# A change to a kernel

A Trainium2 kernel in raw Bass. Each change is traced through the code before it is run; then its result is given, and at the end why.

## The inputs

From the reference program:

~~~python
D_MODEL = 2048
BATCH = 1
SEQ = 256
DEPTH = 2
CHUNK = 64
N_META = 16
N_MIXERS = 2
N_MLA = (DEPTH + N_MIXERS - 1) // N_MIXERS
N_LRU = DEPTH // N_MIXERS
MLA_HEADS = 16
Q_LORA = 512
KV_LORA = 512
QK_NOPE = 128
QK_ROPE = 64
V_HEAD = 128
ROPE_THETA = 10000.0
Q_BLOCK = 128
D_RNN = D_MODEL
RNN_BLOCKS = 16
RNN_BW = D_RNN // RNN_BLOCKS
CONV_W = 4
LRU_C = 8.0
D_FF = -(-8 * D_MODEL // (3 * 256)) * 256
RMS_EPS = 1e-6
NEG_BIG = -1e30
HEAD_DIM = 64
HALF_DIM = HEAD_DIM // 2
N_MIXERS_2 = 4
N_HEADS_PER_MIXER = 8
MIX_WIDTH = N_MIXERS_2 * N_HEADS_PER_MIXER * HEAD_DIM
IN_COLS = 4 * MIX_WIDTH + N_HEADS_PER_MIXER
N_QK_NORMED = 3
DILATED_SEGMENTS = ((128, 1), (512, 4), (2048, 16))
MOBA_BLOCK = 256
MOBA_TOPK = 3
MOBA_Q_CHUNK = 64
NEG = -1e30
SCALE = HEAD_DIM ** -0.5
_drawn_inputs = setup_inputs
def setup_inputs(seed=0):
    out = dict(first_inputs(seed))
    for name, value in second_inputs(seed + 1).items():
        if name != "x":
            out[name + "_2"] = value
    return out
def setup_inputs(seed=0):
    import zlib
    import numpy as np
    out = dict(_drawn_inputs(seed))
    spreads = {}
    factors = {'norm_mix': 4.079,
     'mla_q_norm': 8.0,
     'mla_kv_norm': 8.0,
     'lru_b_gate_a': 8.0,
     'lru_b_gate_x': 8.0,
     'norm_gain_2': 4.891,
     'q_norm_gain_2': 8.0,
     'k_norm_gain_2': 8.0}
    for name, (base, spread) in spreads.items():
        noise = np.random.default_rng([zlib.crc32(name.encode()), seed]).standard_normal(out[name].shape)
        drawn = base * np.exp(spread * noise) if base else spread * noise
        out[name] = __import__('jax').numpy.asarray(drawn.astype(out[name].dtype))
    for name, factor in factors.items():
        out[name] = (out[name] * factor).astype(out[name].dtype)
    return out
~~~

## The kernel

This version passes the check below. Parts that the changes do not touch are left out, as marked.

~~~python
from contextlib import ExitStack
import concourse.bass as bass
import numpy as np
from concourse import mybir
F32 = mybir.dt.float32
F32R = mybir.dt.float32r
ALU = mybir.AluOpType
ACT = mybir.ActivationFunctionType
X = mybir.AxisListType.X
P = 128
D = 2048
KD = D // P
# ... lines 13 to 22 left out
NOPE = 128
ROPE = 64
QK = NOPE + ROPE
VH = 128
MLA_SCALE = QK ** -0.5
# ... lines 28 to 35 left out
RAW = 4
SLOT = 11 * 256
# ... lines 38 to 93 left out
def build(nc, xT, vecs, tables, wf, mla_w_in, mla_w_uq, mla_w_ukv, mla_w_o, lru_w_in, lru_y_gates,
# ... lines 95 to 97 left out
    with ExitStack() as ctx:
        sems = {}
        def sem(name):
            sems[name] = ctx.enter_context(nc.semaphore(name))
            return sems[name]
# ... lines 103 to 107 left out
        raw = sb("raw", [P, RAW, SLOT])
        w_hi = sb("w_hi", [P, 2, SLOT], F32R)
        w_lo = sb("w_lo", [P, 2, SLOT], F32R)
# ... lines 111 to 117 left out
        with ExitStack() as s:
# ... lines 119 to 129 left out
            kn = sb("kn", [P, 2, T], F32, s)
# ... lines 131 to 169 left out
            st2 = sb("st2", [P, 3, 8], F32, s)
            lf = sb("lf", [P, 3, 16], F32, s)
            lf_wide = sb("lf_wide", [P, 2, P], F32, s)
            cum_rows = xn[:, 3, 0:SEQ]
            acc_gained = xn[:, 0:2, 0:SEQ]
            r_final = xn[:, 0, 0:SEQ]
            eps_r2 = xn[:, 2, 0:SEQ]
            r_tok = sb("r_tok", [P, 2, 8], F32, s)
            cq = sb("cq", [P, 2, 8], F32, s)
        ps = ctx.enter_context(nc.psum_tensor("ps", [P, 8, 512], F32))
        def tb(name, rows=slice(0, P)):
            a, b = TC[name]
            return tab[rows, a:b]
        def vc(name, i=0, n=1):
            if isinstance(i, int):
                return vec[:, VC[name] + i:VC[name] + i + n]
# ... lines 186 to 193 stand in the diff
        hi_made = sem("hi_made")
        lo_made = sem("lo_made")
        slot_done = sem("slot_done")
        pair_free = [sem("pair0_free"), sem("pair1_free")]
        tables_in = sem("tables_in")
        ones_made = sem("ones_made")
        vecs_in = sem("vecs_in")
        x_in = [sem(f"x_in{i}") for i in range(4)]
        wf_in = sem("wf_in")
        sq_made = sem("sq_made")
        acc_made = sem("acc_made")
        ss_made = sem("ss_made")
        ln_made = sem("ln_made")
        rstd_made = sem("rstd_made")
        xn_made = sem("xn_made")
        xhi_made = sem("xhi_made")
# ... lines 210 to 308 left out
        def after(place, turns, slots=4, blocks=1):
            return Place(place.n + turns * slots, place.p[0] + turns * blocks, place.p[1] + turns * blocks)
        IN = Place(0, 0, 0)
        HEAD = Place(9, 3, 2)
        WO = after(HEAD, HEADS, 2, 1)
# ... lines 314 to 322 left out
        def up_place(f, half):
            return after(FFN[f], half * (FT + 4))
        def down_place(f, half):
            return after(up_place(f, half), FT)
# ... lines 327 to 342 left out
        R_MADE = (N_FIN.n0, N_NEXT.n0 - 1)
        LN_MADE = (N_FIN.n0 + 2, N_NEXT.n0 + 1)
        def unit_kind(u):
            m = u // 2
            return m, m != 1, m in (0, 2)
        def before(u, what):
            return sum((unit_kind(i)[1], unit_kind(i)[2], unit_kind(i)[0] == 1)[what] for i in range(u))
        NORMED, ROTATED, STICK = 0, 1, 2
        PER_LAYER = [before(UNITS, i) for i in range(3)]
        def cols(w, k0, kn, col, n=256):
            v = w.rearrange("(k p) n -> p k n", p=P)[:, k0:k0 + kn, :]
            return v[:, :, col:col + n] if isinstance(col, int) else v[:, :, bass.ds(col, n)]
        def slot_view(t, i, kn, n):
            return t[:, i, 0:kn * n].rearrange("p (k n) -> p k n", k=kn)
        def chunk_at(t, c):
            return t[:, c, :] if isinstance(c, int) else t[:, bass.ds(c, 1), :].rearrange("p o t -> p (o t)")
# ... lines 359 to 364 stand in the diff
            def load(n, rn, src, kn, width, first=False):
                if not first:
                    sp.wait_ge(lo_made, n - RAW + 1 + 4 * rn)
                sp.dma_start(slot_view(raw, n % RAW, kn, width), src).then_inc(landed[n % RAW], 16)
            def latents(t):
                for i in range(4):
                    load(4 * t + i, 0, cols(mla_w_in, 8 * (i // 2), 8, 512 * t + 256 * (i % 2)), 8, 256)
            xv = xT.rearrange("(k p) t -> p k t", p=P)
            def tokens_in(i):
                sp.dma_start(h[:, 4 * i:4 * i + 4, :], xv[:, 4 * i:4 * i + 4, :]).then_inc(x_in[i], 16)
            tokens_in(0)
            sp.dma_start(vec[:], vecs).then_inc(vecs_in, 16)
            sp.dma_start(slot_view(raw, 0, 8, 256)[:, 0:4, :], cols(mla_w_in, 0, 4, 0)).then_inc(first_in, 16)
            sp.dma_start(slot_view(raw, 0, 8, 256)[:, 4:8, :], cols(mla_w_in, 4, 4, 0)).then_inc(landed[0], 16)
            tokens_in(1)
            load(1, 0, cols(mla_w_in, 0, 8, 256), 8, 256, True)
# ... lines 381 to 387 left out
            with sp.Fori(0, HEADS // 2) as r:
                for i in range(2):
                    load(HEAD.n + 2 * i, r, cols(mla_w_uq, 0, 4, (2 * r + i) * QK, QK), 4, QK)
                    load(HEAD.n + 2 * i + 1, r, cols(mla_w_ukv, 0, 4, (2 * r + i) * 256, 256), 4, 256)
# ... lines 392 to 395 left out
            def ffn(f):
                for half in range(2):
                    with sp.Fori(0, FT) as r:
                        for i in range(4):
                            load(up_place(f, half).n + i, r,
                                 cols(ffn_w_gu[f], 8 * (i // 2), 8, FF * (i % 2) + FH * half + 256 * r), 8, 256)
                    with sp.Fori(0, 4) as r:
                        for i in range(4):
                            load(down_place(f, half).n + i, r,
                                 cols(ffn_w_down[f], KH * half + 11 * (i // 2), 11, 512 * r + 256 * (i % 2)), 11, 256)
            square(WO, mla_w_o)
            ffn(0)
            with sp.Fori(0, 4) as r:
# ... lines 409 to 412 left out
                for x in range(2):
                    load(LRU.n + 6 + x, LRT * r,
                         lru_y_gates[:, bass.ds(2 * r + x, 1), :], 1, WG)
            for half in range(2):
                for i in range(4):
                    load(LWO.n + 4 * half + i, 0, cols(lru_w_o, 8 * half, 8, 256 * i), 8, 256)
# ... lines 419 to 428 left out
            for layer in range(2):
                unit_slots(layer, 0, 0)
                if layer == 0:
                    sp.wait_ge(slot_done, B2.n)
# ... lines 433 to 435 left out
                    for part in range(2):
                        unit_slots(layer, u, part)
                with sp.Fori(0, 4) as r:
                    for i in range(4):
                        k0 = KD * layer + 8 * (i // 2)
                        load(B2.n + 8 * UNITS + i, r + LT * layer,
                             wo2[:, k0:k0 + 8, bass.ds(512 * r + 256 * (i % 2), 256)], 8, 256)
            end = after(B2, 2 * LT)
            out_k = outT.rearrange("(k p) t -> p k t", p=P)
            for r in range(4):
                for x in range(2):
                    sp.wait_ge(pair_free[x], end.p[x] - 3 + r)
                    two = slice(4 * r + 2 * x, 4 * r + 2 * x + 2)
                    sp.dma_start(out_k[:, two, :], h[:, two, META:T]).then_inc(out_done, 16)
            sp.wait_ge(out_done, 8 * 16)
        @block.tensor
# ... lines 452 to 463 stand in the diff
                        for i, (w, a) in enumerate(((hi, a_hi), (hi, a_lo), (lo, a_hi))):
                            if moving_weights:
                                l, r = a[:, k0 + k, c], w[:, k, :]
                            else:
                                l, r = w[:, k, c], a[:, k0 + k, :]
                            mm = pe.matmul(out, l, r, start=first and k == 0 and i == 0,
                                           stop=last and k == kn - 1 and i == 2)
                if more:
                    mm = more()
                mm.then_inc(slot_done, 1)
            def bank(b, n=T, rows=slice(0, P)):
                return ps[rows, b, 0:n]
            def pair_wait(x, count):
                if not isinstance(count, int) or count > 0:
                    pe.wait_ge(pair_free[x], count)
            def turn(place, rn, rp, kn, a_hi, a_lo, tokens, at_chunk=None, behind=None, values=False,
                     more=None):
                for i in range(4):
# ... lines 482 to 485 left out
                    use_slot(place.n + i, rn, kn, 256, kn * last, a_hi, a_lo,
# ... lines 487 to 490 left out
            def turns(place, count, kn, a_hi, a_lo, tokens, at_chunk=None, behind=None, add=0):
                turn(place, add, add, kn, a_hi, a_lo, tokens, at_chunk, behind)
                with pe.Fori(1, count) as r:
                    turn(place, r + add, r + add, kn, a_hi, a_lo, tokens)
            def sum_squares(nm, blocks, tokens, b=4, of=acc):
                pe.wait_ge(acc_made, nm.a0 + blocks + 1)
                for i in range(2):
                    mm = pe.matmul(bank(b, tokens), ones[:], of[:, i, 0:tokens], start=i == 0, stop=i == 1)
                mm.then_inc(ss_made, 1)
# ... lines 500 to 506 left out
            turn(IN, 0, 0, 8, xh, xl, T, normed(N_MIX0))
            sum_squares(N_MIX0, 8, T, 6)
            turn(Place(4, 1, 1), 0, 0, 8, xh, xl, T, behind={1: lambda: sum_squares(N_Q, 2, T, 4)})
            pe.wait_ge(pair_free[0], 2)
            use_slot(8, 0, KD, P, 0, xh, xl, [(bank(0), slice(0, P))], True, True)
            sum_squares(N_KV, 2, T, 5)
            pe.wait_ge(tables_in, 16)
            pe.wait_ge(rope_padded, 6)
            pe.wait_ge(pair_free[0], 3)
            pe.matmul(bank(6), swap, kr_raw[:], start=True, stop=True).then_inc(kr_rot, 1)
            cq = (c_hi[:, 0:NC_LORA, :], c_lo[:, 0:NC_LORA, :])
            ck = (c_hi[:, NC_LORA:, :], c_lo[:, NC_LORA:, :])
            def project(hs, r):
                pair_wait(0, HEAD.p[0] + hs + 2 * r)
                use_slot(HEAD.n + 2 * hs, r, 4, QK, 0, *cq,
                         [(bank(0), slice(0, P)), (bank(1), slice(ROPE, QK))], True, True)
                if hs == 0:
# ... lines 524 to 539 stand in the diff
            def turn_values(hs, r):
                pe.wait_ge(vt_out, hs + 1 + 2 * r)
                for tt in range(3):
                    tn = min(P, T - P * tt)
                    mm = pe.transpose(ps[0:tn, 3, VH * tt:VH * tt + VH], vT[:, P * tt:P * tt + tn], tb("ident"))
                mm.then_inc(v_turned, 1)
            def scores(hs, r):
                u = hs % 2
                if hs == 0:
                    pe.wait_ge(kr_made, 1)
                pe.wait_ge(qr_made, hs + 1 + 2 * r)
                pe.wait_ge(kn_out, hs + 1 + 2 * r)
                for i, (q0, _, keys) in enumerate(QT):
                    out = (ps[:, 4, 0:128], ps[:, 4, 128:384], ps[:, 5, 0:T])[i]
                    pe.matmul(out, qn[:, u, q0:q0 + P], kn[:, u, 0:keys], start=True, stop=False)
                    mm = pe.matmul(out, qr[:, q0:q0 + P], kr[:, 0:keys], start=False, stop=True)
                mm.then_inc(ms_made, 1)
            def turn_probs(hs, r):
# ... lines 558 to 560 left out
                for i, (q0, _, keys) in enumerate(QT):
                    n_q = min(P, QT[1][0]) if i == 0 else P
                    base = (0, 128, 384)[i]
                    for kt in range(-(-keys // P)):
                        n = min(P, keys - P * kt)
                        out = (ps[0:n, 6, q0:q0 + n_q], ps[0:n, 6, T + q0 - 80:T + q0 - 80 + n_q], ps[0:n, 7, 384:512])[kt]
                        mm = pe.transpose(out, ms[0:n_q, base + P * kt:base + P * kt + n], tab[0:n_q, idn:idn + n_q])
                mm.then_inc(mpt_made, 1)
            def values(hs, r):
                u = hs % 2
                pe.wait_ge(mpt_out, hs + 1 + 2 * r)
                pe.wait_ge(pair_free[1], HEAD.p[1] + hs + 1 + 2 * r)
# ... lines 573 to 595 left out
            def ffn(f, nm, tokens):
                for half in range(2):
                    turns(up_place(f, half), FT, 8, x_hi[:, :, 0:tokens], x_lo[:, :, 0:tokens], tokens,
                          normed(nm) if half == 0 else None,
                          {1: lambda: sum_squares(nm, 8, tokens)} if half == 0 else None)
                    def hidden(k):
                        pe.wait_ge(hid_ready, FT * (2 * f + half) + k // 2 + 1)
                    turns(down_place(f, half), 4, 11, hid_hi[:, :, 0:tokens], hid_lo[:, :, 0:tokens], tokens, hidden)
            ffn(0, N_FFN0, T)
            def lru_turn(r, at_chunk=None):
                turn(LRU, LRT * r, LRT * r, 8, xh, xl, T, at_chunk,
                     {1: lambda: sum_squares(N_MIX1, 8, T)} if at_chunk else None)
                def gates(x):
# ... lines 609 to 611 left out
                    for c in range(2):
                        pe.wait_ge(xc_ready, 2 * x + c + 1 + 4 * r)
                        for g in range(2):
                            at = slice(W8 + P * (2 * c + g), W8 + P * (2 * c + g + 1))
                            hi, lo = w_hi[:, n % 2, at], w_lo[:, n % 2, at]
                            for i, (w, a) in enumerate(((hi, xc_hi), (hi, xc_lo), (lo, xc_hi))):
                                mm = pe.matmul(bank(4 + 2 * c + g), w, a[:, 2 * x + c, :], start=i == 0, stop=i == 2)
                    return mm
# ... lines 620 to 630 left out
            for half in range(2):
                for i in range(4):
                    if half == 0:
# ... lines 634 to 637 left out
                    use_slot(LWO.n + 4 * half + i, 0, 8, 256, 8 * half, scan_hi, scan_lo,
                             [(bank(2 * i + m, SEQ), slice(P * m, P * m + P)) for m in range(2)],
                             half == 0, half == 1, at_chunk=split_pairs(0) if i == 0 else None)
# ... lines 641 to 644 left out
            for layer in range(2):
                def scores2(u):
# ... lines 647 to 653 left out
                    for hd in range(4):
                        rows = slice(64 * (hd % 2), 64 * (hd % 2) + 64)
                        q, k = qk[rows, hd // 2, :], qk[rows, 2 + hd // 2, :]
                        if m == 1:
                            pe.matmul(ps[:, 4 + hd, 0:256], k[:, 0:P], q, start=True, stop=True)
                            mm = pe.matmul(ps[:, 4 + hd, 256:384], k[:, P:256], q[:, P:256], start=True, stop=True)
# ... lines 660 to 662 left out
                        mm = pe.matmul(low, q[:, 0:P], k[:, 0:P], start=True, stop=not forget)
# ... lines 664 to 667 left out
                        mm = pe.matmul(high, q[:, P:256], k, start=True, stop=not forget)
                        if forget:
                            mm = pe.matmul(high, select, cum_rows[rows, :], start=False, stop=True)
                    mm.then_inc(s_made, 1)
                def turn_probs2(u):
                    if unit_kind(u)[0] == 1:
                        pe.wait_ge(sp_made, before(u, STICK) + 1 + 2 * layer)
                        for hd in range(4):
# ... lines 676 to 678 left out
                            mm = pe.matmul(ps[:, 4 + hd, 256:384], tb("after"), w[:, 256:384], start=True, stop=True)
                        mm.then_inc(after_made, 1)
                    else:
                        pe.wait_ge(p_made, 2 * (before(u, NORMED) + 1 + PER_LAYER[NORMED] * layer))
                        for hd in range(4):
                            for a in (0, 128, 256):
                                mm = pe.transpose(ps[:, 4 + hd, a:a + P], s2[:, hd, a:a + P], tb("ident"))
                        mm.then_inc(pt_made, 1)
                def values2(u):
                    pe.wait_ge(pt_ready, 2 * (u + 1 + UNITS * layer))
                    for hd in range(4):
# ... lines 690 to 693 left out
                        mm = pe.matmul(out[:, P:256], v2[:, 1, vh], p2[:, hd, 256:384], start=False, stop=True)
                    mm.then_inc(o_made, 1)
                def both_parts(table, first_bank):
                    for x in range(2):
                        for part in range(2):
                            mm = pe.matmul(ps[:, first_bank + x, :], table[:],
                                           head_hl[:, part, 2 * x:2 * x + 2, :].rearrange("p a t -> p (a t)"),
                                           start=part == 0, stop=part == 1)
                    return mm
                def head_squares(u):
                    if unit_kind(u)[1]:
# ... lines 705 to 707 left out
                        mm = both_parts(pairs_r, 5)
                        mm.then_inc(ss2_made, 1)
                def rotate(u):
                    if unit_kind(u)[2]:
                        pe.wait_ge(y2_split, before(u, ROTATED) + 1 + PER_LAYER[ROTATED] * layer)
                        mm = both_parts(swap_r, 6)
                        mm.then_inc(rot2_made, 1)
# ... lines 715 to 719 left out
                for u in range(UNITS):
# ... lines 721 to 723 left out
                    if u == 0:
# ... lines 725 to 727 left out
                        for k in range(1, KD):
                            pe.matmul(ps[0:8, 7, 0:SEQ], wf_hl[:, k, 0:8], xl2[:, k, :], start=False, stop=False)
                            mm = pe.matmul(ps[0:16, 7, 0:SEQ], wf_hl[:, k, :], xh2[:, k, :], start=False, stop=k == KD - 1)
                        mm.then_inc(f_made, 1)
                    else:
                        turn_probs2(u - 1)
                    def turn_forget():
                        pe.wait_ge(fT_made, 1 + layer)
                        pe.wait_ge(rstd_made, R_MADE[layer])
                        for tt in range(2):
                            for part in range(2):
                                mm = pe.matmul(ps[:, 4, 8 * tt:8 * tt + 8], fT[:, P * tt:P * tt + P],
                                               tab[0:16, TC["ident"][0] + 8 * part:TC["ident"][0] + 8 * part + 8],
                                               start=part == 0, stop=part == 1)
                        mm.then_inc(f_turned, 1)
                        for tt in range(2):
                            mm = pe.matmul(ps[:, 4, 32 + 8 * tt:40 + 8 * tt], rstd[:, P * tt:P * tt + P],
                                           tab[:, TC["ident"][0]:TC["ident"][0] + 8], start=True, stop=True)
                        mm.then_inc(r_turned, 1)
# ... lines 747 to 757 left out
                            values2(u - 1)
                        else:
                            turn_forget()
                        head_squares(u)
                    behind = {0: behind_first, 2: lambda u=u: rotate(u)}
                    if u == 0:
                        behind[1] = sum_forget
                    turn(after(place, 1), rl, rl, 8, xh2, xl2, SEQ, behind=behind, values=True)
                    scores2(u)
                def last_unit(k):
                    if k == KD - 6:
                        turn_probs2(UNITS - 1)
                    if k == KD - 3:
                        values2(UNITS - 1)
                    if k % 2 == 0:
                        pe.wait_ge(sp_ready, 8 + k // 2 + 1 + 8 * layer)
                turns(after(B2, 2 * UNITS), 4, 8, xh2, xl2, SEQ, last_unit, add=rl)
        @block.scalar
# ... lines 776 to 784 stand in the diff
                act.activation(sq[:, b % 2, :, 0:tokens], src, ACT.Square).then_inc(sq_made, 1)
            def rsqrt(nm, width, tokens, b=4, sym=0):
                act.wait_ge(ss_made, nm.n0 + 1 + sym)
                act.activation(rstd[:, 0:tokens], ps[:, b, 0:tokens], ACT.Ln, bias=EPS, scale=1.0 / width).then_inc(ln_made, 1)
                act.wait_ge(ln_made, nm.n0 + 1 + sym)
                act.activation(rstd[:, 0:tokens], rstd[:, 0:tokens], ACT.Exp, scale=-0.5).then_inc(rstd_made, 1)
            def upper(nm, chunks, to, tokens, sym=0, behind=None):
                for c in range(chunks):
                    act.wait_ge(xn_made, nm.x0 + c + 1 + 16 * sym)
                    act.activation(to[:, c, 0:tokens], xn[:, c % 4, 0:tokens], ACT.Copy).then_inc(xhi_made, 1)
                    if behind:
                        behind(c)
            def split(src, blocks, tokens):
                for b in blocks:
                    act.activation(x_hi[:, 2 * b:2 * b + 2, 0:tokens], src[:, 2 * b:2 * b + 2, :], ACT.Copy).then_inc(sp_hi, 1)
            def start(place, width, rn=0):
                for i in range(2):
                    hi(place.n + i, rn, width)
            def turn(place, rn, width, read_out, tail, before_last=None, behind_last=None):
                hi(place.n + 2, rn, width)
                if before_last:
                    before_last()
                hi(place.n + 3, rn, width)
# ... lines 808 to 817 left out
            def turns(place, count, width, read_out=lambda r: nothing, tail=None, add=0, begin=0):
                with act.Fori(begin, count - 1) as r:
                    turn(place, r + add, width, read_out(r), width)
                turn(place, count - 1 + add, width, read_out(count - 1), tail)
            def squares_of(place, nm, tokens, add=0, sym=0):
                def of(r):
                    def one(x):
                        act.wait_ge(pair_free[x], place.p[x] + 1 + r + add)
                        act.activation(sq[:, x, :, 0:tokens], h[:, bass.ds(4 * r + 2 * x, 2), T - tokens:T],
                                       ACT.Square).then_inc(sq_made, 1)
                    return one
                return of
            def scaled_upper(nm, chunks, gain, tokens):
                for c in chunks:
                    act.activation(x_hi[:, c, 0:tokens], h[:, c, T - tokens:T], ACT.Copy, scale=gain(c)).then_inc(xhi_made, 1)
            def mix_gain(c):
                return vc("norm_mix", c)
            act.wait_ge(vecs_in, 16)
# ... lines 836 to 842 stand in the diff
            scaled_upper(N_MIX0, range(4, 8), mix_gain, T)
            hi(1, 0, W8)
            for b in range(4):
                square(N_MIX0, h[:, 2 * b:2 * b + 2, :], b, T)
            act.wait_ge(x_in[2], 16)
            scaled_upper(N_MIX0, range(8, 12), mix_gain, T)
            hi(2, 0, W8)
            act.wait_ge(x_in[3], 16)
            scaled_upper(N_MIX0, range(12, 16), mix_gain, T)
            for b in range(4, 8):
                square(N_MIX0, h[:, 2 * b:2 * b + 2, :], b, T)
            for t, nm in enumerate((N_Q, N_KV)):
                def latents(x):
                    act.wait_ge(slot_done, 4 * t + x + 3)
                    src = ps[:, 2 * x:2 * x + 2, 0:T]
                    act.activation(cr[:, 4 * t + 2 * x:4 * t + 2 * x + 2, :], src, ACT.Copy)
# ... lines 859 to 885 left out
            hi(HEAD.n, 0, 4 * QK)
            latent_rsqrt(N_KV)
            upper(N_KV, NC_LORA, c_hi[:, NC_LORA:, :], T)
            hi(HEAD.n + 1, 0, 4 * 256)
            def probs_out(hs, r):
                act.wait_ge(mpt_made, hs + 1 + 2 * r)
                act.activation(mpt[:, 0:464], ps[:, 6, 0:464], ACT.Copy)
                act.activation(mpt[0:16, 464:528], ps[0:16, 7, 448:512], ACT.Copy).then_inc(mpt_out, 1)
            def exps(hs, r):
                act.wait_ge(ms_max, hs + 1 + 2 * r)
                for i, (a, b) in enumerate(((0, 128), (128, 384), (384, 656))):
                    e = act.activation(ms[:, a:b], ms[:, a:b], ACT.Exp, bias=mstat[:, 0, i:i + 1], accum_out=mstat[:, 1, i:i + 1])
                e.then_inc(ms_exp, 1)
            def head_result(hs, r):
                act.wait_ge(mo_made, hs + 1 + 2 * r)
                dst = chunk_at(x_hi, hs if isinstance(r, int) else 2 * r + hs)
                act.activation(dst, ps[:, 7, 0:T], ACT.Copy).then_inc(mo_hi, 1)
            def head_step(hs, r, widths=(4 * QK, 4 * 256)):
                u = hs % 2
                hi(HEAD.n + 2 * hs + 2, r, widths[0])
                act.wait_ge(slot_done, HEAD.n + 2 * hs + 1 + 4 * r)
                act.activation(qn[:, u, :], ps[:, 0, 0:T], ACT.Copy).then_inc(qn_made, 1)
                act.wait_ge(kn_done, hs + 1 + 2 * r)
                act.activation(kn[:, u, :], ps[:, 2, 0:T], ACT.Copy).then_inc(kn_out, 1)
                hi(HEAD.n + 2 * hs + 3, r, widths[1])
                act.wait_ge(slot_done, HEAD.n + 2 * hs + 2 + 4 * r)
                act.activation(vT[:], ps[:, 3, 0:T], ACT.Copy).then_inc(vt_out, 1)
                if hs > 0:
                    probs_out(hs - 1, r)
                act.wait_ge(v_turned, hs + 1 + 2 * r)
                act.activation(vv[:, u, 0:2, :], ps[:, 3, 0:2 * VH].rearrange("p (a v) -> p a v", a=2), ACT.Copy)
                act.activation(vv[0:16, u, 2, :], ps[0:16, 3, 2 * VH:3 * VH], ACT.Copy).then_inc(pair_free[1], 1)
                exps(hs, r)
                if hs > 0:
                    head_result(hs - 1, r)
            head_step(0, 0)
            with act.Fori(0, HEADS // 2 - 1) as r:
                head_step(1, r)
                head_step(2, r)
            head_step(HEADS - 1, 0, (W8, W8))
            hi(WO.n + 2, 0, W8)
            probs_out(HEADS - 1, 0)
            hi(WO.n + 3, 0, W8)
            head_result(HEADS - 1, 0)
            def into_norm(place, width, nm, gain, tokens, begin=0):
                squares = squares_of(place, nm, tokens)
                with act.Fori(begin, 3) as r:
                    turn(place, r, width, squares(r), width)
                hi(place.n + 2, 3, width)
                hi(place.n + 3, 3, width)
# ... lines 936 to 952 left out
            def ffn(f, nm, tokens, next_norm, next_gain):
                for half in range(2):
                    place = up_place(f, half)
                    base = FT * (2 * f + half)
                    def read_out(r):
                        def one(x):
# ... lines 959 to 961 left out
                            else:
                                act.wait_ge(gated_made, base + r + 1)
                                act.activation(hid_hi[:, bass.ds(2 * r, 2), 0:tokens], gated[:, :, 0:tokens],
                                               ACT.Copy).then_inc(hidhi_made, 1)
                        return one
                    if half == 0:
# ... lines 968 to 974 left out
                    turns(place, FT, W8, read_out, W11, begin=1 - half)
                    down = down_place(f, half)
                    if half == 0:
                        turns(down, 4, W11, tail=W8)
                    else:
                        into_norm(down, W11, next_norm, next_gain, tokens)
# ... lines 981 to 999 left out
            def lru_turn(r, first, before_tail=None):
                rn = LRT * r
                def conv_out(x):
                    for c in (2 * x, 2 * x + 1):
                        act.wait_ge(conv_step, 16 * r + 8 * x + 6 + c % 2 + 1)
                        act.activation(xc_hi[:, c, :], xc[:, c, :], ACT.Copy).then_inc(xch_made, 1)
                def sigmoids(x):
                    act.wait_ge(slot_done, LRU.n + 4 + x + 3 + 4 * rn)
# ... lines 1008 to 1025 left out
                hi(LRU.n + 6, rn, WG)
                conv_out(0)
                hi(LRU.n + 7, rn, WG)
# ... lines 1029 to 1031 left out
                if before_tail:
                    act.wait_ge(slot_done, LRU.n + 8 + 4 * rn)
# ... lines 1034 to 1070 left out
            for layer in range(2):
# ... lines 1072 to 1074 left out
                act.activation(wf_hl[:, :, 0:8], chunk_at(wf_raw, layer).rearrange("p (a b) -> p a b", b=8), ACT.Copy).then_inc(wfhi_made, 1)
# ... lines 1076 to 1101 left out
                def turned(u):
# ... lines 1103 to 1105 left out
                    else:
                        act.wait_ge(pt_made, before(u, NORMED) + 1 + PER_LAYER[NORMED] * layer)
                        act.activation(p2[:, 0:2, :], ps[:, 4:6, 0:384], ACT.Copy).then_inc(pt_ready, 1)
                for u in range(UNITS):
# ... lines 1110 to 1112 left out
                    def queries_keys(x):
                        act.wait_ge(slot_done, n + x + 3 + 4 * rl)
                        src = ps[:, 2 * x:2 * x + 2, 0:SEQ]
                        act.activation(qk[:, 2 * x:2 * x + 2, :], src, ACT.Copy)
                        act.activation(t1[:, 2 * x:2 * x + 2, :], src, ACT.Square).then_inc(pair_free[x], 1)
                        if x == 1:
                            act.wait_ge(pair_free[1], B2.p[1] + 2 * u + 1 + rl)
                            act.activation(head_hl[:, 0, :, :], t1[:], ACT.Copy).then_inc(sq2_hi, 1)
# ... lines 1121 to 1136 left out
                    def values_gates(x):
                        act.wait_ge(slot_done, n + 4 + x + 3 + 4 * rl)
                        if x == 0:
                            if u == 0:
                                act.wait_ge(r_tok_made, 1 + layer)
                            for tt in range(2):
                                c = act.activation(v2[:, tt, :], ps[:, tt, 0:256], ACT.Copy, scale=r_tok[:, tt, 0:1])
# ... lines 1144 to 1147 left out
                    def rotated_upper():
                        act.wait_ge(y2_made, before(u, ROTATED) + 1 + PER_LAYER[ROTATED] * layer)
                        act.activation(head_hl[:, 0, :, :], qk[:], ACT.Copy).then_inc(y2_hi, 1)
# ... lines 1151 to 1158 left out
                act.wait_ge(y_made, UNITS * (layer + 1))
                split(yT, (7,), SEQ)
                out_place = after(out_place, LT * layer)
                if layer == 0:
                    squares = squares_of(out_place, N_NEXT, SEQ)
                    hi(out_place.n + 4, 0, W8)
                    squares(0)(0)
                    hi(out_place.n + 5, 0, W8)
                    squares(0)(1)
                    into_norm(out_place, W8, N_NEXT, layer_gain(1), SEQ, 1)
                else:
                    hi(out_place.n + 4, 0, W8)
                    hi(out_place.n + 5, 0, W8)
                    with act.Fori(1, 3) as r:
                        turn(out_place, r, W8, nothing, W8)
                    turn(out_place, 3, W8, nothing, None)
# ... lines 1175 to 1183 stand in the diff
                dve.memset(acc[:], 0.0).then_inc(acc_made, 1)
            def accumulate(nm, b, tokens, sym=0):
                dve.wait_ge(sq_made, nm.sq0 + b + 1 + 8 * sym)
                dve.wait_ge(acc_made, nm.a0 + b + 1 + 9 * sym)
                dve.tensor_tensor(acc[:, :, 0:tokens], acc[:, :, 0:tokens],
                                  sq[:, b % 2, :, 0:tokens], ALU.add).then_inc(acc_made, 1)
            def norm(nm, src, chunks, gain, hi_to, lo_to, tokens, sym=0, behind=None):
                dve.wait_ge(rstd_made, nm.n0 + sym)
                def lower(c):
                    dve.wait_ge(xhi_made, nm.hi0 + c + 1 + 16 * sym)
                    dve.tensor_tensor(lo_to[:, c, 0:tokens], xn[:, c % 4, 0:tokens],
                                      hi_to[:, c, 0:tokens].bitcast(F32), ALU.subtract).then_inc(x_ready, 1)
                for c in range(chunks):
                    dst = xn[:, c % 4, 0:tokens] if lo_to is not None else src[:, c, :]
                    dve.scalar_tensor_tensor(dst, src[:, c, :], gain(c), rstd[:, 0:tokens],
                                             ALU.mult, ALU.mult).then_inc(xn_made, 1)
# ... lines 1200 to 1205 left out
            def split(src, blocks, tokens, count):
                for b in blocks:
                    dve.wait_ge(sp_hi, count + b + 1)
                    dve.tensor_tensor(x_lo[:, 2 * b:2 * b + 2, 0:tokens], src[:, 2 * b:2 * b + 2, :],
                                      x_hi[:, 2 * b:2 * b + 2, 0:tokens].bitcast(F32), ALU.subtract).then_inc(sp_ready, 1)
            def start(place, width, rn=0):
                for i in range(2):
                    lo(place.n + i, rn, width)
            def turn(place, rn, width, read_out, tail):
                lo(place.n + 2, rn, width)
                lo(place.n + 3, rn, width)
# ... lines 1217 to 1222 left out
            def turns(place, count, width, read_out, tail=None, begin=0):
                with dve.Fori(begin, count - 1) as r:
                    turn(place, r, width, read_out(r), width)
                turn(place, count - 1, width, read_out(count - 1), tail)
            def add_residual(place, tokens, nm=None, add=0, sym=0):
                def of(r):
                    def one(x):
                        dve.wait_ge(slot_done, place.n + x + 3 + 4 * (r + add))
# ... lines 1231 to 1240 left out
            def into_norm(place, width, nm, gain, tokens, begin=0):
                ro = add_residual(place, tokens, nm)
                def scaled_lower(chunks):
                    for c in chunks:
                        dve.wait_ge(xhi_made, nm.hi0 + c + 1)
                        dve.scalar_tensor_tensor(x_lo[:, c, 0:tokens], h[:, c, T - tokens:T], gain(c),
                                                 x_hi[:, c, 0:tokens].bitcast(F32), ALU.mult, ALU.subtract).then_inc(x_ready, 1)
                for r in range(begin, 1):
                    turn(place, r, width, ro(r), width)
                with dve.Fori(max(begin, 1), 3) as r:
                    turn(place, r, width, ro(r), width)
                lo(place.n + 2, 3, width)
                lo(place.n + 3, 3, width)
# ... lines 1254 to 1261 left out
            def rms(tokens):
                return rstd[:, 0:tokens].unsqueeze(1).broadcast_to([P, 2, tokens])
            dve.memset(ones[:], 1.0).then_inc(ones_made, 1)
            for t in (kr_raw, kr, qr_raw, qr):
                dve.memset(t[0:64, :], 0.0).then_inc(rope_padded, 1)
            dve.memset(vv[:, :, 2, :], 0.0).then_inc(rope_padded, 1)
            dve.memset(mpt[:, 464:528], 0.0).then_inc(rope_padded, 1)
            clear(N_MIX0)
            dve.sem_inc(mo_ready, 1)
            dve.wait_ge(vecs_in, 16)
            dve.tensor_tensor(vc("norm_2", 0, KD), vc("norm_2", 0, KD), vc("norm_final", 0, KD), ALU.mult).then_inc(gains_made, 1)
            dve.wait_ge(gains_made, 1)
            def mix_lower(chunks):
                for c in chunks:
                    dve.wait_ge(xhi_made, c + 1)
# ... lines 1277 to 1285 stand in the diff
            mix_lower(range(4, 8))
            lo(1, 0, W8)
            for b in range(4):
                accumulate(N_MIX0, b, T)
            mix_lower(range(8, 12))
            lo(2, 0, W8)
            mix_lower(range(12, 16))
            for b in range(4, 8):
                accumulate(N_MIX0, b, T)
            lo(3, 0, W8)
            clear(N_Q)
            dve.tensor_scalar(eps_r[:], ps[:, 6, 0:T], EPS / D, EPS * EPS, ALU.mult, ALU.add).then_inc(eps_r_made, 1)
            lo(4, 0, W8)
            accumulate(N_Q, 0, T)
            lo(5, 0, W8)
            accumulate(N_Q, 1, T)
# ... lines 1302 to 1314 left out
            lo(HEAD.n, 0, 4 * QK)
            dve.wait_ge(slot_done, 9)
# ... lines 1317 to 1321 left out
            lo(HEAD.n + 1, 0, 4 * 256)
# ... lines 1323 to 1331 left out
            def head_result(hs, r):
                dve.wait_ge(mo_hi, hs + 1 + 2 * r)
                k = hs if isinstance(r, int) else 2 * r + hs
                dve.tensor_tensor(chunk_at(x_lo, k), ps[:, 7, 0:T], chunk_at(x_hi, k).bitcast(F32),
                                  ALU.subtract).then_inc(mo_ready, 1)
            def head_step(hs, r, widths=(4 * QK, 4 * 256)):
                dve.wait_ge(slot_done, HEAD.n + 2 * hs + 1 + 4 * r)
# ... lines 1339 to 1341 left out
                lo(HEAD.n + 2 * hs + 2, r, widths[0])
# ... lines 1343 to 1345 left out
                dve.wait_ge(pair_free[0], HEAD.p[0] + hs + 1 + 2 * r)
                dve.wait_ge(r1_made, hs + 1 + 2 * r)
                dve.tensor_tensor(qr[top, :], r1[top, :], r2[top, :], ALU.add).then_inc(qr_made, 1)
                lo(HEAD.n + 2 * hs + 3, r, widths[1])
# ... lines 1350 to 1384 left out
            def ffn(f, nm, tokens, next_norm, next_gain):
                for half in range(2):
                    place = up_place(f, half)
                    base = FT * (2 * f + half)
                    def read_out(r):
                        def one(x):
                            if x == 0:
                                dve.wait_ge(slot_done, place.n + 3 + 4 * r)
# ... lines 1393 to 1396 left out
                            dve.wait_ge(slot_done, place.n + 4 + 4 * r)
# ... lines 1398 to 1405 left out
                            dve.tensor_tensor(hid_lo[:, at, 0:tokens], gated[:, :, 0:tokens],
                                              hid_hi[:, at, 0:tokens].bitcast(F32), ALU.subtract).then_inc(hid_ready, 1)
                        return one
                    turns(place, FT, W8, read_out, W11)
                    down = down_place(f, half)
                    if half == 0:
                        turns(down, 4, W11, add_residual(down, tokens), W8)
                        clear(next_norm)
                    else:
                        into_norm(down, W11, next_norm, next_gain, tokens)
# ... lines 1416 to 1462 left out
            def lru_turn(r, first, before_tail=None):
                rn = LRT * r
                def x_half(x):
                    dve.wait_ge(slot_done, LRU.n + x + 3 + 4 * rn)
# ... lines 1467 to 1483 left out
                def conv_lower(x):
                    for c in (2 * x, 2 * x + 1):
                        dve.wait_ge(xch_made, c + 1 + 4 * r)
                        dve.tensor_tensor(xc_lo[:, c, :], xc[:, c, :], xc_hi[:, c, :].bitcast(F32),
                                          ALU.subtract).then_inc(xc_ready, 1)
# ... lines 1489 to 1504 left out
                lo(LRU.n + 6, rn, WG)
                conv_lower(0)
                conv(1)
                lo(LRU.n + 7, rn, WG)
                conv_lower(1)
                for x in range(2):
# ... lines 1511 to 1513 left out
                    dve.wait_ge(slot_done, LRU.n + 4 + x + 3 + 4 * rn)
# ... lines 1515 to 1533 left out
            for i in range(4):
                x = i % 2
                lo(LWO.n + 6 + i, 0, W8)
                dve.wait_ge(slot_done, LWO.n + 5 + i)
# ... lines 1538 to 1557 left out
            for layer in range(2):
                rl = LT * layer
                dve.wait_ge(wfhi_made, 1 + layer)
                dve.tensor_tensor(wf_hl[:, :, 8:16], chunk_at(wf_raw, layer).rearrange("p (a b) -> p a b", b=8),
                                  wf_hl[:, :, 0:8].bitcast(F32), ALU.subtract).then_inc(wf_ready, 1)
# ... lines 1563 to 1602 left out
                def probabilities(u):
                    if unit_kind(u)[0] == 1:
# ... lines 1605 to 1609 left out
                        dve.tensor_tensor(s2[:], s2[:], p2[:], ALU.subtract)
# ... lines 1611 to 1619 left out
                def turned(u):
                    if unit_kind(u)[0] == 1:
                        sd = before(u, STICK) + 2 * layer
                        dve.wait_ge(after_made, 1 + sd)
                        dve.tensor_tensor(s2[:], s2[:], S4, ALU.subtract).then_inc(stick_chain, 1)
                        dve.wait_ge(stick_act, 3 + 3 * sd)
                        for i in range(2):
                            half = tb("stick").unsqueeze(1).broadcast_to([P, 2, 384])
                            dve.tensor_tensor(p2[:, 2 * i:2 * i + 2, :], s2[:, 2 * i:2 * i + 2, :], half,
# ... lines 1629 to 1637 left out
                for u in range(UNITS):
# ... lines 1639 to 1650 left out
                    for i in range(4, 6):
                        if not is_normed:
                            x = i - 4
                            dve.wait_ge(slot_done, n + x + 3 + 4 * rl)
# ... lines 1655 to 1662 left out
                    if is_normed:
                        dve.wait_ge(sq2_hi, 1 + nd)
                        dve.tensor_tensor(head_hl[:, 1, :, :], t1[:], head_hl[:, 0, :, :].bitcast(F32),
                                          ALU.subtract).then_inc(sq2_made, 1)
# ... lines 1667 to 1710 left out
                    if rotated:
                        dve.wait_ge(y2_hi, 1 + rd)
                        dve.tensor_tensor(head_hl[:, 1, :, :], qk[:], head_hl[:, 0, :, :].bitcast(F32),
                                          ALU.subtract).then_inc(y2_split, 1)
# ... lines 1715 to 1721 left out
                    dve.wait_ge(slot_done, n + 4 + 1 + 3 + 4 * rl)
# ... lines 1723 to 1786 left out
~~~

## The check

Each version is built for the chip and then run in the instruction-level simulator with its race detector on. The run must end, and the outputs must be finite and agree with the reference within bounds. A version can fail by a data race, a semaphore race, a deadlock, NaN or inf, wrong values, a read of memory that it has not written, or a refusal by the build. The simulator fills memory that was never written with NaN and refuses most reads of bytes that still belong to an earlier tile.

## Change 1, to the kernel above

~~~diff
--- before.py
+++ after.py
@@ -186,8 +186,9 @@
             return vec[:, bass.ds(VC[name] + i, n)]
         landed = [sem(f"landed{i}") for i in range(RAW)]
         first_in = sem("first_in")
-        first_hi = sem("first_hi")
-        first_lo = sem("first_lo")
+        hi_half = sem("hi_half")
+        lo_half = sem("lo_half")
+        slot_half = sem("slot_half")
         rmix_made = sem("rmix_made")
         eps_added = sem("eps_added")
         eps_r_made = sem("eps_r_made")
@@ -359,6 +360,8 @@
         W8 = 8 * 256
         W11 = 11 * 256
         WG = W8 + 4 * P
+        def first_part(width):
+            return {W8: 4 * 256, W11: 6 * 256, WG: 4 * 256, 4 * QK: 2 * QK, 4 * 256: 2 * 256}[width]
         block = ctx.enter_context(nc.Block())
         @block.sync
         def _(sp):
@@ -452,12 +455,14 @@
         def _(pe):
             def use_slot(n, rn, kn, width, k0, a_hi, a_lo, outs, first, last, moving_weights=False, at_chunk=None,
                          more=None):
-                if n != IN.n:
-                    pe.wait_ge(lo_made, n + 1 + 4 * rn)
                 hi, lo = slot_view(w_hi, n % 2, kn, width), slot_view(w_lo, n % 2, kn, width)
+                half = (kn + 1) // 2
                 for k in range(kn):
-                    if n == IN.n and k % 4 == 0:
-                        pe.wait_ge((first_lo, lo_made)[k // 4], 1)
+                    if k == 0:
+                        pe.wait_ge(lo_half, n + 1 + 4 * rn)
+                    if k == half:
+                        mm.then_inc(slot_half, 1)
+                        pe.wait_ge(lo_made, n + 1 + 4 * rn)
                     if at_chunk is not None:
                         at_chunk(k0 + k)
                     for out, c in outs:
@@ -524,16 +529,19 @@
                     pe.wait_ge(x_ready, N_KV.hi0 + NC_LORA)
                 pair_wait(1, HEAD.p[1] + hs + 2 * r)
                 n = HEAD.n + 2 * hs + 1
-                pe.wait_ge(lo_made, n + 1 + 4 * r)
                 hi, lo = slot_view(w_hi, n % 2, 4, 256), slot_view(w_lo, n % 2, 4, 256)
                 passes = ((hi, ck[0]), (hi, ck[1]), (lo, ck[0]))
                 for k in range(4):
+                    if k % 2 == 0:
+                        pe.wait_ge((lo_half, lo_made)[k // 2], n + 1 + 4 * r)
                     for i, (w, a) in enumerate(passes):
                         mm = pe.matmul(bank(2), w[:, k, 0:P], a[:, k, :], start=k == 0 and i == 0, stop=k == 3 and i == 2)
                 mm.then_inc(kn_done, 1)
                 pe.wait_ge(qr_out, hs + 1 + 2 * r)
                 pe.matmul(bank(1), swap, qr_raw[:], start=True, stop=True).then_inc(q_rot, 1)
                 for k in range(4):
+                    if k == 2:
+                        mm.then_inc(slot_half, 1)
                     for i, (w, a) in enumerate(passes):
                         mm = pe.matmul(bank(3), w[:, k, P:2 * P], a[:, k, :], start=k == 0 and i == 0, stop=k == 3 and i == 2)
                 mm.then_inc(slot_done, 1)
@@ -776,9 +784,13 @@
         def _(act):
             def hi(n, rn, width):
                 act.wait_ge(landed[n % RAW], 16 * (n // RAW + 1) + 16 * rn)
+                a = first_part(width)
+                if n >= 2:
+                    act.wait_ge(slot_half, n - 1 + 4 * rn)
+                act.activation(w_hi[:, n % 2, 0:a], raw[:, n % RAW, 0:a], ACT.Copy).then_inc(hi_half, 1)
                 if n >= 2:
                     act.wait_ge(slot_done, n - 1 + 4 * rn)
-                act.activation(w_hi[:, n % 2, 0:width], raw[:, n % RAW, 0:width], ACT.Copy).then_inc(hi_made, 1)
+                act.activation(w_hi[:, n % 2, a:width], raw[:, n % RAW, a:width], ACT.Copy).then_inc(hi_made, 1)
             def square(nm, src, b, tokens, sym=0):
                 if b >= 2:
                     act.wait_ge(acc_made, nm.a0 + b + 9 * sym)
@@ -836,7 +848,7 @@
             act.wait_ge(x_in[0], 16)
             scaled_upper(N_MIX0, range(4), mix_gain, T)
             act.wait_ge(first_in, 16)
-            act.activation(w_hi[:, 0, 0:W8 // 2], raw[:, 0, 0:W8 // 2], ACT.Copy).then_inc(first_hi, 1)
+            act.activation(w_hi[:, 0, 0:W8 // 2], raw[:, 0, 0:W8 // 2], ACT.Copy).then_inc(hi_half, 1)
             act.wait_ge(landed[0], 16)
             act.activation(w_hi[:, 0, W8 // 2:W8], raw[:, 0, W8 // 2:W8], ACT.Copy).then_inc(hi_made, 1)
             act.wait_ge(x_in[1], 16)
@@ -1175,9 +1187,13 @@
         @block.vector
         def _(dve):
             def lo(n, rn, width):
+                a = first_part(width)
+                dve.wait_ge(hi_half, n + 1 + 4 * rn)
+                dve.tensor_tensor(w_lo[:, n % 2, 0:a], raw[:, n % RAW, 0:a],
+                                  w_hi[:, n % 2, 0:a].bitcast(F32), ALU.subtract).then_inc(lo_half, 1)
                 dve.wait_ge(hi_made, n + 1 + 4 * rn)
-                dve.tensor_tensor(w_lo[:, n % 2, 0:width], raw[:, n % RAW, 0:width],
-                                  w_hi[:, n % 2, 0:width].bitcast(F32), ALU.subtract).then_inc(lo_made, 1)
+                dve.tensor_tensor(w_lo[:, n % 2, a:width], raw[:, n % RAW, a:width],
+                                  w_hi[:, n % 2, a:width].bitcast(F32), ALU.subtract).then_inc(lo_made, 1)
             def clear(nm, sym=0):
                 if nm.n0 > 0:
                     dve.wait_ge(ss_made, nm.n0 + sym)
@@ -1277,9 +1293,9 @@
                     dve.scalar_tensor_tensor(x_lo[:, c, :], h[:, c, :], vc("norm_mix", c), x_hi[:, c, :].bitcast(F32),
                                              ALU.mult, ALU.subtract).then_inc(x_ready, 1)
             mix_lower(range(4))
-            dve.wait_ge(first_hi, 1)
+            dve.wait_ge(hi_half, 1)
             dve.tensor_tensor(w_lo[:, 0, 0:W8 // 2], raw[:, 0, 0:W8 // 2], w_hi[:, 0, 0:W8 // 2].bitcast(F32),
-                              ALU.subtract).then_inc(first_lo, 1)
+                              ALU.subtract).then_inc(lo_half, 1)
             dve.wait_ge(hi_made, 1)
             dve.tensor_tensor(w_lo[:, 0, W8 // 2:W8], raw[:, 0, W8 // 2:W8], w_hi[:, 0, W8 // 2:W8].bitcast(F32),
                               ALU.subtract).then_inc(lo_made, 1)
~~~

### Trace

1. Hunks in order.
 - Semaphores: `first_hi` and `first_lo` go; `hi_half`, `lo_half` and `slot_half` come.
 - `first_part(width)`: maps 2048→1024, 2816→1536, 2560→1024, 768→384, 1024→512.
 - `use_slot`: waits on `lo_half` at k=0. At k=half it attaches `slot_half` to the preceding matmul, then waits on `lo_made`.
 - `project`, second slot: `lo_half`/`lo_made` waits at k=0 and k=2 of the bank 2 loop, and a `slot_half` increment in the bank 3 loop.
 - Scalar `hi`: two copies into `w_hi[:, n % 2]`, gated by `slot_half` and then `slot_done`.
 - Slot 0 on scalar: `first_hi` becomes `hi_half`.
 - Vector `lo`: two subtractions into `w_lo`.
 - Slot 0 on vector: the same renaming.

2. Does each slot raise each new semaphore exactly once? Slot 0 raises `hi_half` and `lo_half` by its own lines to 1; every later `hi` and `lo` adds one. `use_slot` adds one `slot_half` per slot, since 0 < half < kn for kn = 4, 8, 11 and 16. `project` covers its second slot by hand in the bank 3 loop. After slot n the count is n+1, so `wait_ge(slot_half, n - 1 + 4 * rn)` means that slot n-2 has passed its half. Counts agree.

3. Is the `mm` that takes the increment the right one? In `use_slot`, at k=half, `mm` is the last matmul of chunk half-1, before `at_chunk` of this k. In `project`, at k=2 of the second loop, it is the bank 3 matmul of k=1, and `kn_done` sits on an earlier one (bank 2, k=3). The Trainium skill's TensorE page says matmuls start and complete in program order, so the increment also covers the matmuls before it.

4. Does the half of the reader equal the half of the writer within one slot? kn=8: half 4, 4*256=1024. kn=11: half 6, 1536. QK slot: 2*192=384. Slot 8, `use_slot(8, 0, KD, P, ...)`: half 8, 8*128=1024. The second head slot: 2 chunks of 256, 512. For WG, the gate columns start at W8=2048 and are read in `more()`, after the `lo_made` wait. RAW is closed for all of these by `lo_half`, then `lo_made`.

5. Can the waits form a cycle? `hi(n)` waits for the half of slot n-2, whose matmuls need only `lo_half` and `lo_made` of n-2, emitted earlier. The raw ring is released by `lo_made`, which now follows both subtractions of its slot in the vector queue. The second subtraction waits on `hi_made`, whose copy waits on slot n-2's `slot_done`. No cycle in the printed lines.

6. WAR on `w_hi`: the first copy of slot n writes `[0:a_n]`, but `slot_half` frees only the half of slot n-2, which is `a_{n-2}`. Is a_n ≤ a_{n-2} always? Steady loops have equal first parts at equal parity: odd slots of width 768, even slots of width 1024 in the heads; 2048 in W8 turns. Early transition: slot 9 (a=384) follows slot 7 (1024), and slot 10 (512) follows slot 8 (1024). Both are covered. A head loop middle trip, slot 20 after slot 18: 512 and 512, covered.

7. End of the heads: the last step is `head_step(HEADS - 1, 0, (W8, W8))`, hs=15. It issues `hi(HEAD.n + 32, 0, W8)` = slot 41 and `hi(HEAD.n + 33, 0, W8)` = slot 42, each with a=1024. Their predecessors are slot 39 (QK, half at 384, end 768) and slot 40 (half at 512, end 1024). So a grows from 512 to 1024 at slot 42, and from 384 to 1024 at slot 41.

8. Does another wait cover slot 42? Scalar order in `head_step(15)`: `hi(41)`, wait `slot_done` 40, copy `qn`, wait `kn_done` 16, copy `kn`, `hi(42, 0, W8)`, and only then wait `slot_done` 41. `hi(42)` waits `landed[2]`, then `slot_half` ≥ 41, then copies `raw[:, 2, 0:1024]` into `w_hi[:, 0, 0:1024]`. The wait `slot_done` ≥ 41 comes after that copy.

9. TensorE at that time: slot 40 in `project`, 40 % 2 = 0, the same buffer. `kn_done` comes after the bank 2 loop. In the bank 3 loop, `slot_half` becomes 41 when k=1 ends. Then k=2 reads `w[:, 2, 128:256]`, elements 640 to 767, and k=3 reads 896 to 1023, both from `w_hi`, with `w_lo` in the third pass. The scalar copy overwrites 512 to 1023. `kn_done` precedes those reads, so it orders nothing about them, and no other wait stands between. These six matmuls have no wait of their own ahead of them, so they run just as the copy becomes free to start.

10. Could `landed[2]` hold it back? `load` of slot 42 waits `lo_made` 39, slot 38's raw data consumed; the DMA has no tie to slot 40's matmuls. It may delay the copy but never orders it. `w_lo` has the same fault: `lo(42)` waits only `hi_half` 43 and writes `w_lo[:, 0, 0:1024]`, with the same `slot_half` behind it.

11. Slot 41 over slot 39: copying 0:1024 after `slot_half` 40 overlaps chunks 2 and 3 (384 to 767). The next scalar wait for `slot_done` 40 again comes later. The tensor engine's overall head order is left out, so slot 42 is the firmer case.

12. Other growth: W8 to W11 between up and down products: a=1536 over a half of 1024 would hit elements 1024 to 1535. The tail order in scalar `turn` is left out, and its reads of the banks may already wait for `slot_done`; undecided. W11 to W8 and W8 to WG do not grow.

13. Legality: copies and subtractions keep their dtypes and memories, with only column bounds changed. Three semaphores replace two. Nothing there would stop the build.

14. Weighing: counts, halves within a slot and liveness hold. The transition from head slots to output weight slots lets scalar write `w_hi` while TensorE still reads it, with nothing ordering the two on any schedule. The values could also be corrupted, but the race detector should meet the unordered accesses first. The forecast is a data race at slots 41 and 42.

Verdict before the run: it fails with a data race (chance of passing: 4 in 100).

### Result

The version failed with a data race.

~~~text
RaceCondition: Single-core race (core 0)
WRITE(w_hi) without proper synchronization with prior op READ(w_hi) which is PE instruction #1449, but this WRITE is only synchronized with PE instructions through #1447.
Prior Instruction I-1687 :  PE Matmult out=[dt.float32@ps_set:[[4096, 128], [1, 272]]] in=[dt.float32r@c_lo_set+544:[[2176, 128], [1, 272]], dt.float32r@w_hi_set+3200:[[5632, 128], [1, 128]]] start_tensor_calc=False stop_tensor_calc=False tile_size=(128, 128) tile_position=(0, 0) 
Current Instruction I-16235 : ACT Activation wait:S[slot_half]>=40 out=[dt.float32r@w_hi_set+2816:[[5632, 128], [1, 1024]]] in=[dt.float32@raw_set+2816:[[11264, 128], [1, 1024]], 0, 1, 0] func=ActivationFunctionType.Copy  update:S[hi_half]++1
~~~

## Trying a fix

Step 11 found it: the ACT write, `slot_half>=40`, `w_hi_set+2816`, is slot 41; the PE read at `+3200` is slot 39, element 384. Step 9 gives slot 42. Both need `slot_done` first. Step 12's `W11` growth needs an equal first part, 1024, on both sides.

~~~diff
--- before.py
+++ after.py
@@ -362,5 +362,5 @@
         WG = W8 + 4 * P
         def first_part(width):
-            return {W8: 4 * 256, W11: 6 * 256, WG: 4 * 256, 4 * QK: 2 * QK, 4 * 256: 2 * 256}[width]
+            return {W8: 4 * 256, W11: 4 * 256, WG: 4 * 256, 4 * QK: 2 * QK, 4 * 256: 2 * 256}[width]
         block = ctx.enter_context(nc.Block())
         @block.sync
@@ -457,5 +457,5 @@
                          more=None):
                 hi, lo = slot_view(w_hi, n % 2, kn, width), slot_view(w_lo, n % 2, kn, width)
-                half = (kn + 1) // 2
+                half = 4 if kn == 11 else (kn + 1) // 2
                 for k in range(kn):
                     if k == 0:
@@ -787,5 +787,5 @@
                 a = first_part(width)
                 if n >= 2:
-                    act.wait_ge(slot_half, n - 1 + 4 * rn)
+                    act.wait_ge(slot_done if n in (WO.n, WO.n + 1) else slot_half, n - 1 + 4 * rn)
                 act.activation(w_hi[:, n % 2, 0:a], raw[:, n % RAW, 0:a], ACT.Copy).then_inc(hi_half, 1)
                 if n >= 2:
~~~

`WO.n` is 9 + 32 = 41, so exactly slots 41 and 42 wait for the whole predecessor, as before the change. The `hi_half` wait passes that order to `w_lo`. With 1024 for `W11` and four chunks in the reader, no other printed transition grows. Each slot still raises `slot_half` once. The restored waits passed before, so a deadlock is unlikely; the risk is a left-out call with another width or order. Chance of passing: 88 in 100.

The patched version passed the check.

The run confirms that the reported race is gone, though the version was not run on a chip. The patch cures the fault: slots 41 and 42 now wait for their whole predecessors before the first write. They give up their early start, and a `W11` slot gives up two chunks of its first part. No run tested the `W11` lines alone, so the need for them is not proven.

## Why change 1 failed

The rule comes from the code: `slot_half` frees only the predecessor's first part, so a slot may not have a larger first part than the slot two before it unless something else orders the write. Before the change the single copy in `hi` waited for `slot_done` of slot n-2, which covered every width.

A chip can be harmed: the Trainium skill's architecture page says engines run in parallel unless a semaphore orders them. The pending matmuls could take slot 41's weights; not run.

The trace in hindsight. The forecast before the first run was right. Steps 6 and 7 decided it.

Step 5 is false in "need only `lo_half` and `lo_made`": `project` also has `pair_wait` and `qr_out` waits, though no cycle appeared. Step 11's caution was fair: an earlier wait of the scalar engine could have covered slot 39's reads, depending on the left-out head order on TensorE. The message shows that none did.

Slot 42's `w_hi` race follows from the printed lines, its `w_lo` race in step 10 is likely; neither was reported. The restored wait removes both.

Step 12 rested on left-out lines; the results do not settle whether W8 to W11 raced, and the patched version no longer has that growth.

To carry over. When one release of a double-buffered slot is split into a half and a full signal, compare each slot's first part with that of the slot two before it at every change of width, not only in the steady loops. Where it grows, look ahead of the first write for a wait that covers the earlier slot's reads of the extra part; a wait on the full signal is one.
